# A change to a kernel

A Trainium2 kernel in raw Bass. Each change is traced through the code before it is run; then its result is given, and at the end why.

## The inputs

From the reference program:

~~~python
D_MODEL = 1024
BATCH = 1
SEQ = 1024
DEPTH = 1
DEC_BATCH = 8
DEC_SEQ = 4
PAST_LEN = 512
PAGE_SIZE = 128
HEAD_DIM = 64
MIX_W = D_MODEL
RW_W = MIX_W // 2
ATT_W = MIX_W - RW_W
RW_HEADS = RW_W // HEAD_DIM
ATT_HEADS = ATT_W // HEAD_DIM
IDX_HEADS = 4
IDX_DIM = 64
MAX_TOPK = 256
Q_BLOCK = 128
W_LORA = 64
A_LORA = 64
G_LORA = 128
GN_EPS = 64e-5
LN_EPS = 1e-5
D_FF = 11 * D_MODEL // 4
CONV_W = 3
NUM_BUCKETS = 32
MAX_DISTANCE = 128
DEEPNORM_ALPHA = (2 * DEPTH) ** 0.25
DEEPNORM_BETA = (8 * DEPTH) ** -0.25
SHIFT_COLS = 3 * RW_W + W_LORA + A_LORA + G_LORA
ATT_COLS = 3 * ATT_W + IDX_HEADS * IDX_DIM + IDX_DIM + IDX_HEADS
IN_COLS = SHIFT_COLS + ATT_COLS
kernel_name = 'rwkv7_dsa_hybrid_step'
~~~

The reference program's inputs, by name, type and shape:

~~~text
x_prompt: float32 [1, 1024, 1024]
x_sample: float32 [8, 4, 1024]
cache_k: float32 [1, 40, 128, 8, 64]
cache_v: float32 [1, 40, 128, 8, 64]
cache_kidx: float32 [1, 40, 128, 64]
page_table: int32 [8, 4]
state_wkv: float32 [1, 8, 8, 64, 64]
state_shift: float32 [1, 8, 1, 1792]
state_conv: float32 [1, 8, 2, 2816]
rel_bias: float32 [32, 8]
w_in: float32 [1, 1024, 3652]
shift_mu: float32 [1, 1792]
rw_w0: float32 [1, 512]
rw_w_up: float32 [1, 64, 512]
rw_a0: float32 [1, 512]
rw_a_up: float32 [1, 64, 512]
rw_g_up: float32 [1, 128, 512]
rw_k_k: float32 [1, 512]
rw_k_a: float32 [1, 512]
rw_r_k: float32 [1, 8, 64]
rw_gn_g: float32 [1, 512]
rw_gn_b: float32 [1, 512]
w_out: float32 [1, 1024, 1024]
ln1_g: float32 [1, 1024]
ln1_b: float32 [1, 1024]
ffn_w_up: float32 [1, 1024, 5632]
ffn_conv_w: float32 [1, 3, 2816]
ffn_conv_b: float32 [1, 2816]
ffn_w_down: float32 [1, 2816, 1024]
ln2_g: float32 [1, 1024]
ln2_b: float32 [1, 1024]
~~~

## The kernel

This version passes the check below. Parts that the changes do not touch are left out, as marked.

~~~python
import math
from contextlib import ExitStack
import numpy as np
import concourse.bass as bass
from concourse import mybir
F32 = mybir.dt.float32
F16 = mybir.dt.float16
I32 = mybir.dt.int32
U32 = mybir.dt.uint32
ALU = mybir.AluOpType
ACT = mybir.ActivationFunctionType
AX = mybir.AxisListType
# ... lines 13 to 21 left out
HP = H // 2
# ... lines 23 to 40 left out
C = 64
DC = math.exp(-0.5)
# ... lines 43 to 60 left out
class Banks:
    def __init__(self):
        self.names, self.by, self.nth = {}, [], []
    def add(self, name, by):
        assert name not in self.names
        self.names[name] = len(self.by)
        self.nth.append(self.by.count(by) + 1)
        self.by.append(by)
    def number(self, name):
        return self.names[name]
UNITS = [(j, hp) for j in range(TQ) for hp in range(HP)]
def blocks4(j):
    return [list(range(b, min(b + 4, j + 1))) for b in range(0, j + 1, 4)]
def pt_by(j, h, q):
    return "dve" if h % 2 == 1 and q == len(blocks4(j)) - 1 else "act"
SAMPLE_STEPS = {3: ("slogits", 0), 4: ("sexp", 0), 10: ("slogits", 1), 11: ("sexp", 1),
                14: ("sprobs", 0), 16: ("svalues", 0), 17: ("sheads", 0),
                18: ("sprobs", 1), 20: ("svalues", 1), 21: ("sheads", 1)}
# ... lines 79 to 85 stand in the diff
PAGES_AHEAD = 14
BIAS_BY = ("dve", "act")
BIAS_STEPS = {4: ("sbias", 0), 6: ("sbias", 1)}
def att_order():
    n = len(UNITS)
    steps = [("lg", 0), ("ex", 0)]
    for u in range(n + 1):
        if u + 1 < n:
            steps.append(("lg", u + 1))
        if u in SAMPLE_STEPS:
            steps.append(SAMPLE_STEPS[u])
        if u >= 1:
            steps.append(("av", u - 1))
        if u < n:
            steps.append(("pt", u))
        if u >= 1:
            steps.append(("mx", u - 1))
        if u + 1 < n:
            steps.append(("ex", u + 1))
        for step in FIRST_ITEM.get(u, ()):
            steps.append(("rw", step))
    return steps
WI_STEP = (0, 1)
def plan_banks():
# ... lines 110 to 116 left out
    def token_rows(slab, by, first=1, ahead=None):
        for t in range(first if ahead is None else ahead):
            b.add(("row", slab, t), by)
        b.add(("part", slab), by)
        for t in (first, TQ, *range(first + 1, TQ)):
# ... lines 122 to 143 left out
    for kind, u in att_order():
# ... lines 145 to 164 left out
def sample_banks(b, kind, g):
    if kind == "slogits":
        for k in (1, 0):
            b.add(("slg", g, k), "dve")
    if kind == "sprobs":
        for k in range(2):
            b.add(("spt", g, k), "act")
    if kind == "svalues":
        b.add(("sav", g), "act")
    if kind == "sheads":
        b.add(("sat", g), "act")
# ... lines 176 to 192 stand in the diff
        items = {"p": k, "a": k - 1, "b": k - 2, "c": k - 3, "d": k - 4}
        for kind, who, *x in RW_PERIOD:
            if who == "z0":
                if k == 1:
                    steps.append((kind, 0))
                continue
            if who == "s":
# ... lines 200 to 210 stand in the diff
    "am": (("am", 0, "act"), ("am", 1, "act")), "wz": (("wz", 0, "act"), ("wz", 1, "act")),
# ... lines 212 to 218 stand in the diff
    "zload": tuple(("zload", c, "act") for c in range(HP)), "zout": tuple(("zout", c, "act") for c in range(HP)),
    "zst": tuple(("zst", c, "dve") for c in range(HP)), "zcen": (("zcen", "act"),), "zvar": (("zvar", "act"),)}
def rw_step_banks(b, kind, i, *x):
    for name, *y, by in RW_BANKS.get(kind, ()):
        b.add((name, i, *y), by)
    if kind == "ch":
        b.add(("ch", i, *x), "dve")
    if kind == "tl":
        b.add(("tl", i, *x), "act")
    if kind == "sm":
        for h in range(2):
            b.add(("sm", i, *x, h), "dve")
    if kind == "lp":
# ... lines 232 to 234 left out
    if kind == "lx":
# ... lines 236 to 240 left out
def ln1_order():
    steps = []
    for t in range(TQ + 1 + 2):
        if t == TQ - 2:
            steps.append(("part", t))
        if t <= TQ:
            steps.append(("row", t))
        if t >= 2:
            steps.append(("t1", t - 2))
        if t == TQ:
            steps += [("up", (0, 0)), ("up", (1, 0))]
        if t == TQ + 1:
            steps += [("up", (0, 1)), ("up", (1, 1))]
    return steps
# ... lines 255 to 272 left out
    for kind, t in ln1_order():
# ... lines 274 to 333 left out
for _name, _a in CONSTS.items():
# ... lines 335 to 337 left out
def rconstants():
    r = np.arange(P)
    f = np.float32
    j, t = r[:, None] % C, np.arange(C)[None, :]
    before, upto = j < t, j <= t
# ... lines 343 to 348 left out
    c["cen"] = (np.eye(P) - (r[:, None] // D == r[None, :] // D) / D).astype(f)
# ... lines 350 to 358 left out
for _name, _a in RCONSTS.items():
    RCONST_AT[_name] = (N_RCONST, _a.shape[1])
    N_RCONST += _a.shape[1]
def step_kernel(nc, i, o):
    ctx = ExitStack()
    with ctx:
# ... lines 365 to 484 left out
        filled = sem("filled")
# ... lines 486 to 525 left out
        def out_dma(eng, dst, src):
            outs[0] += 1
            return eng.dma_start(dst, src).then_inc(outs_done, 16)
        pages_in = [sem(f"pages_in{q}") for q in range(4)]
        wkv_out, wkvs_out, rconsts_in, rawl_in, raw_in, zr_in, s_in, lowrank_in, mx_ready = (sem(n) for n in (
            "wkv_out", "wkvs_out", "rconsts_in", "rawl_in", "raw_in", "zr_in", "s_in", "lowrank_in", "mx_ready"))
        derived_ready, state_placed, lor_scaled, lor_shifted, lor_ready = (sem(n) for n in (
            "derived_ready", "state_placed", "lor_scaled", "lor_shifted", "lor_ready"))
        scaled, shifted, gates_ready, sq_ready, ll_ready, exp_ready, rk_ready, norm_ready, p_done = (sem(n) for n in (
            "scaled", "shifted", "gates_ready", "sq_ready", "ll_ready", "exp_ready", "rk_ready", "norm_ready", "p_done"))
        lor_tanh = sem("lor_tanh")
        ones2_in, masks_in, gup_in = sem("ones2_in"), sem("masks_in"), sem("gup_in")
        xi_ready, st0_ready, rstd_ready, fo_hi = (sem(n) for n in ("xi_ready", "st0_ready", "rstd_ready", "fo_hi"))
        al_ready = [sem("al_ready_even"), sem("al_ready_odd")]
        (zg_ready, zll_ready, zexp_ready, zsq_ready, zrk_ready, zn_ready, zp_done, zin_ready, zu_ready, zv_ready, zy_ready, zs_done,
         zr_ready, zfo_ready, zfo_hi, z_done) = (sem(n) for n in (
            "zg_ready", "zll_ready", "zexp_ready", "zsq_ready", "zrk_ready", "zn_ready", "zp_done", "zin_ready", "zu_ready",
            "zv_ready", "zy_ready", "zs_done", "zr_ready", "zfo_ready", "zfo_hi", "z_done"))
        def bc(a, n):
            return a.unsqueeze(1).broadcast_to([a.shape[0], n, a.shape[1]])
        def bcl(a, n):
            return a.unsqueeze(2).broadcast_to([a.shape[0], a.shape[1], n])
        def sample_attention_tensor(pe, mm, kind, g):
            def logits(g):
                b = open_bank(pe, ("slg", g, 1))
                mm(b[:, 0:NS], REP[0:NS, P * g:P * g + P], SIX[0:NS, PAST:LS], True, False)
                mm(b[:, 0:NS], HIREP[0:H * NT, :], SBIAS[0:H * NT, PAST:LS], False, False)
                for hp in range(HP):
                    for q in range(4):
                        last = mm(b[32 * q:32 * q + 32, 0:NS], QBD[:, 4 * g + q, hp, :], KTT[:, hp, T:TOK], False, hp == HP - 1)
                last.then_inc(filled, 1)
# ... lines 557 to 602 left out
        def sample_attention_scalar(act, kind, g):
            if kind == "sexp":
                act.wait_ge(snm_ready, g + 1)
                act.activation(SP[:, g, :], SP[:, g, :], ACT.Exp, bias=SST[:, g, 2:3],
# ... lines 607 to 676 left out
        LL, E2, TM, TM2, KK = (region(HT) for _ in range(5))
# ... lines 678 to 680 left out
        EX = region(8, C + 1)
# ... lines 682 to 689 left out
        NORM = [(YS, SQ, YC, RSTD, FO)] * (NI - 1) + [tuple(words(XT0 + HT * n, HT) for n in range(5))]
# ... lines 691 to 694 left out
        Y0 = region(4, 2, C)
# ... lines 696 to 700 left out
        SM = [words(a, 8, 4, C) for a in SETS]
        TL = [words(a + 2048, 4, 3, P) for a in SETS]
        AM = [words(a + 3584, 8, C) for a in SETS]
        AL = [[words(a + 4096 + 512 * n, 8, C) for n in range(2)] for a in SETS]
        WZ = [words(a + 4096, 8, P) for a in SETS]
        TI = [words(a + 5120, 4, 2, C) for a in SETS]
        XI = [words(a + 5632, 8, C) for a in SETS]
        PP = [words(a + 6144, 2, 4, C) for a in SETS]
# ... lines 709 to 727 left out
        ZLL, ZE2, ZE3, ZN, ZKK, ZKM = (region(HP, NS) for _ in range(6))
# ... lines 729 to 734 left out
        MSM, ML, M0T, EYE2 = rcon("msm"), rcon("ml", 5, C), rcon("m0t"), rcon("eye2")
        CEN, ZMSK, ZAM, EYE32, BSEL = (rcon(n) for n in ("cen", "zmsk", "zam", "eye32", "bsel"))
# ... lines 737 to 765 left out
        def rw_sync(sp, load_slab):
# ... lines 767 to 776 left out
            for n in range(2, NI):
                sp.wait_ge(shifted, 3 * n)
                rw_raw_dma(sp, n)
                if n == 2:
                    emptied(sp, ("zout", 0, HP - 1))
# ... lines 782 to 788 left out
                if n >= 5 and n % 2 == 1:
                    c = (n - 5) // 2
                    emptied(sp, ("ch", 2 * c + 1, 7))
                    sp.dma_start(o["wkv_p"][c], ST[:, 2 * TQ, :]).then_inc(wkv_out, 16)
            sp.wait_ge(p_done, NI)
            emptied(sp, ("bo", NI - 1))
            sp.wait_ge(filled, plan.number(("am", NI - 1, 1)) + 1)
            load_slab(SL_OUT)
            load_slab(SL_OUT + 1)
            for c in range(2, HP):
                emptied(sp, ("ch", 2 * c + 1, 7))
                sp.dma_start(o["wkv_p"][c], ST[:, 2 * TQ, :]).then_inc(wkv_out, 16)
        def rw_tensor(pe, mm, out_halves):
            low = {"zw": (BOTH[0], 0, WAUP), "za": (BOTH[1], 0, WAUP), "zg": (slice(0, P), 1, GUP)}
# ... lines 803 to 806 left out
            def gate(i):
# ... lines 808 to 815 left out
            def ss(i):
# ... lines 817 to 819 left out
                channel_sums("ss", i, ONES2, TM)
            def bo(i):
                pe.wait_ge(rk_ready, i + 1)
                channel_sums("bo", i, ONES2, TM)
            def tl(i, blk):
                if blk == 0:
                    pe.wait_ge(p_done, i + 1)
                b = open_bank(pe, ("tl", i, blk))
# ... lines 828 to 830 left out
            def score_products(i, bp):
                bs = [open_bank(pe, ("sm", i, bp, h)) for h in range(2)]
                for k in range(2):
                    for m in range(2):
                        t = slice(P * (2 * bp + k) + C * m, P * (2 * bp + k) + C * m + C)
                        for a, c0 in ((BE, 0), (GA, 2 * C)):
                            for h in range(2):
                                last = mm(bs[h][BOTH[m], 4 * C * k + c0:4 * C * k + c0 + 2 * C], a[BOTH[h], t],
                                          kr_pair(i)[BOTH[h], :, t], True, True)
                                if (k, m, c0) == (1, 1, 2 * C):
                                    last.then_inc(filled, 1)
            def am(i):
                bs = [open_bank(pe, ("am", i, h)) for h in range(2)]
                for k in range(4):
                    for m in range(2):
                        t = slice(P * k + C * m, P * k + C * m + C)
                        for h in range(2):
                            last = mm(bs[h][BOTH[m], C * k:C * k + C], KRB[BOTH[h], 0, t], BE[BOTH[h], t], True, True)
# ... lines 849 to 851 left out
            def bv(i):
                sm, tlq = SM[i % 2], TL[i % 2]
                if i == 0:
                    pe.wait_ge(rconsts_in, 16)
                emptied(pe, ("tl", i, 3))
                emptied(pe, ("sm", i, 1, 1))
                b = open_bank(pe, ("bv", i))
                for n, (k, h) in enumerate(units):
                    for s in BOTH:
                        last = mm(b[s, D * n:D * n + D], sm[s, n, 2, :], tlq[s, k, 0, D * h:D * h + D], True, True)
                last.then_inc(filled, 1)
            def level_products(i, l):
# ... lines 864 to 870 left out
                for w in range(4):
                    for e in range(2):
                        for m in range(2):
                            last = mm(bs[m][BOTH[e], C * w:C * w + C], al[BOTH[m], 2 * w + e, :], x[BOTH[m], 2 * w + e, :], True, True)
# ... lines 875 to 880 left out
            def level_update(i, l):
# ... lines 882 to 885 left out
                for w in range(4):
                    for m in range(2):
                        for e in range(2):
                            last = mm(bs[e][BOTH[m], C * w:C * w + C], ti[BOTH[e], w, m, :], pp[BOTH[e], m, w, :], True, True)
                            if (w, m) == (3, 1):
                                last.then_inc(filled, 1)
            def wz(i):
                x, kb = XI[i % 2], KB[i % 2]
                emptied(pe, ("bv", i))
# ... lines 895 to 901 left out
            def gh(i):
# ... lines 903 to 924 left out
            def ry(i):
                w, t, sm = WZ[i % 2], TL[i % 2], SM[i % 2]
                bs = [open_bank(pe, ("r", i, m)) for m in range(2)]
                for k in range(4):
                    for h in range(2):
                        for m in range(2):
                            last = mm(bs[m][BOTH[h], C * k:C * k + C], w[BOTH[m], 4 * h + k, 0:D], sm[BOTH[m], 4 * h + k, 1, :],
# ... lines 932 to 935 left out
                for k in range(4):
                    for h in range(2):
                        for m in range(2):
                            mm(bs[m][BOTH[h], C * k:C * k + C], t[BOTH[m], k, 0, D * h:D * h + D], sm[BOTH[m], 4 * h + k, 3, :],
                               True, False)
                    for h in range(2):
                        for m in range(2):
                            last = mm(bs[m][BOTH[h], C * k:C * k + C], w[BOTH[m], 4 * h + k, D:P], sm[BOTH[m], 4 * h + k, 1, :],
# ... lines 944 to 946 left out
            def ch(i, n):
# ... lines 948 to 951 left out
                else:
                    emptied(pe, ("ch", i, n - 1) if n else ("ch", i - 1, 7))
                b = open_bank(pe, ("ch", i, n))
# ... lines 955 to 957 left out
            def y(i):
                emptied(pe, ("r", i, 1))
                emptied(pe, ("ch", i, 6))
                b = open_bank(pe, ("y", i))
                for n in range(8):
                    for s in BOTH:
                        last = mm(b[s, C * n:C * n + C], ST[s, 8 * (i % 2) + n, :], RT3[s, n // 2, C * (n % 2):C * (n % 2) + C],
                                  True, True)
                last.then_inc(filled, 1)
            def cen(i):
                emptied(pe, ("y", i))
                channel_sums("cen", i, CEN, NORM[i][0])
            def var(i):
                emptied(pe, ("cen", i))
                channel_sums("var", i, ONES2, NORM[i][1])
            def zg(i):
                low_rank(i, "zg")
# ... lines 975 to 977 left out
            heads = [(e, h4) for e in range(2) for h4 in range(4)]
            pair_of = lambda e, h4: 2 * e + h4 // 2
            def zgate(_):
                pe.wait_ge(gup_in, 16)
                for name in ("zw", "za", "zg"):
                    s, q, up = low[name]
                    b = open_bank(pe, ("z" + name, 0))
                    for c in range(HP):
                        last = mm(b[:, NS * c:NS * c + NS], up[s, P * c:P * c + P], sampled(LOR[s, q, :]), True, True)
                    last.then_inc(filled, 1)
# ... lines 988 to 994 stand in the diff
                pe.wait_ge(zp_done, 1)
                b = open_bank(pe, ("ztl", 0))
                for n, a in enumerate((ZKR[:, :, 0, :], ZX[:, 8:12, :], ZBE, ZGA)):
                    for e, h4 in heads:
                        s = BOTH[h4 % 2]
                        last = mm(b[rows_of(h4), 4 * D * e + D * n:4 * D * e + D * n + D], a[s, pair_of(e, h4), :], IDN[s, s], True, True)
                last.then_inc(filled, 1)
            def zsm(_):
                b = open_bank(pe, ("zsm", 0))
                for n, a in enumerate((ZBE, ZGA)):
# ... lines 1005 to 1014 left out
            def za2(_):
                emptied(pe, ("ztl", 0))
                emptied(pe, ("zam", 0))
                b = open_bank(pe, ("za2", 0))
# ... lines 1019 to 1027 left out
            def zx(_):
                emptied(pe, ("zbv", 0))
                pe.wait_ge(zin_ready, 1)
                b = open_bank(pe, ("zx", 0))
# ... lines 1032 to 1035 left out
            def zwt(_):
                emptied(pe, ("zx", 0))
                bs = [open_bank(pe, ("zwt", 0, q)) for q in range(2)]
# ... lines 1039 to 1048 left out
            def zload(_):
                pe.wait_ge(s_in, 16 * 4 * HP)
                for c in range(HP):
                    b = open_bank(pe, ("zload", 0, c))
# ... lines 1053 to 1055 left out
            def zout(_):
                pe.wait_ge(zs_done, 1)
                for c in range(HP):
                    b = open_bank(pe, ("zout", 0, c))
# ... lines 1060 to 1062 left out
            def zws(_):
                emptied(pe, ("zload", 0, HP - 1))
                emptied(pe, ("zwt", 0, 1))
                for e in range(2):
                    b = open_bank(pe, ("zws", 0, e))
# ... lines 1068 to 1071 left out
            def zy(_):
# ... lines 1073 to 1079 left out
                pe.wait_ge(zu_ready, 2)
# ... lines 1081 to 1092 left out
            def zst(_):
                pe.wait_ge(zv_ready, 2)
                for c in range(HP):
                    e = c // 2
                    b = open_bank(pe, ("zst", 0, c))
                    for h in range(2):
                        r = rows_of(2 * (c % 2) + h)
                        mm(b[BOTH[h], :], ZTL[r, e, 1, :], ZUE[r, e, :], True, False)
                    for h in range(2):
                        r = rows_of(2 * (c % 2) + h)
                        last = mm(b[BOTH[h], :], ZTL[r, e, 2, :], ZVE[r, e, :], False, True)
                    last.then_inc(filled, 1)
            def zcen(_):
                pe.wait_ge(zy_ready, 1)
                channel_sums("zcen", 0, CEN, flat(ZY), P)
            def zvar(_):
                emptied(pe, ("zcen", 0))
# ... lines 1110 to 1116 stand in the diff
                    steps[kind](*at)
            return step
        def rw_scalar(act, link, split):
            def lmix(n):
                if n == 0:
                    act.wait_ge(rawl_in, 64)
                    act.wait_ge(derived_ready, 1)
                    act.wait_ge(state_placed, 1)
                act.activation(LOR[:, n, :], RAWL[:, n, 1:UC + 1], ACT.Copy, scale=OMMU[:, 12 + n:13 + n]).then_inc(lor_scaled, 1)
            def ltanh(n):
                act.wait_ge(lor_shifted, n + 1)
# ... lines 1128 to 1131 left out
            def scale(i, n):
# ... lines 1133 to 1138 left out
                if n == 2 and i:
                    act.wait_ge(filled, plan.number(("tl", i - 1, 3)) + 1)
                act.activation(dst, RAW[:, slot, 1:HT + 1], ACT.Copy, scale=OMMU[:, tile:tile + 1]).then_inc(scaled, 1)
            def gate(i):
                c = slice(i // 2, i // 2 + 1)
                b = wait_job(act, ("zw", i))
                act.activation(SG, b[:, :], ACT.Tanh, bias=W0H[:, c], scale=0.5).then_inc(freed["act"], 1)
                b = wait_job(act, ("za", i))
                act.activation(THA, b[:, :], ACT.Tanh, bias=A0H[:, c], scale=0.5).then_inc(freed["act"], 1)
                emptied(act, ("zw", i))
                act.activation(SG, SG, ACT.Copy, bias=0.5, scale=0.5).then_inc(gates_ready, 1)
            def square(i):
                act.wait_ge(shifted, 3 * i + 1)
# ... lines 1152 to 1162 stand in the diff
            def norm(i):
                act.activation(TM2, TM2, ACT.Exp, scale=-0.5).then_inc(norm_ready, 1)
            def tl(i, blk):
                if (i, blk) == (0, 0):
                    act.wait_ge(heads_lo, len(UNITS))
                if (i, blk) == (1, 0):
                    act.wait_ge(zp_done, 1)
                b = wait_job(act, ("tl", i, blk))
                act.activation(KB[i % 2][:, blk:8:4, 0, :], b[:, 0:P].rearrange("p (h i) -> p h i", h=2), ACT.Copy)
                act.activation(flat(TL[i % 2][:, blk, :, :]), b[:, P:512], ACT.Copy).then_inc(freed["act"], 1)
            def am(i):
                for h in range(2):
                    b = wait_job(act, ("am", i, h))
                    act.activation(flat(AM[i % 2][:, 4 * h:4 * h + 4, :]), b[:, 0:4 * C], ACT.Copy).then_inc(freed["act"], 1)
            def bv(i):
                b = wait_job(act, ("bv", i))
                act.activation(KB[i % 2][:, :, 1, :], b.rearrange("p (u i) -> p u i", i=D), ACT.Copy).then_inc(freed["act"], 1)
            def level_products(i, l):
                for m in range(2):
                    b = wait_job(act, ("p", i, l, m))
                    act.activation(flat(PP[i % 2][:, m, :, :]), b[:, 0:4 * C], ACT.Copy).then_inc(freed["act"], 1)
# ... lines 1184 to 1189 left out
            def ry(i):
                if i:
                    emptied(act, ("y", i - 1))
                for m in range(2):
                    b = wait_job(act, ("y0", i, m))
                    act.activation(Y0[:, :, m, :], b[:, 0:4 * C].rearrange("p (k t) -> p k t", t=C), ACT.Copy).then_inc(freed["act"], 1)
            def cen(i):
                if i:
                    emptied(act, ("zg", i - 1))
                b = wait_job(act, ("cen", i))
                act.activation(NORM[i][1], b[:, :], ACT.Square)
                act.activation(NORM[i][2], b[:, :], ACT.Copy).then_inc(freed["act"], 1)
            def var(i):
                b = wait_job(act, ("var", i))
                act.activation(NORM[i][3], b[:, :], ACT.Ln, bias=GNEPS, scale=1.0 / D).then_inc(freed["act"], 1)
            def rstd(i):
                emptied(act, ("var", i))
                act.activation(NORM[i][3], NORM[i][3], ACT.Exp, scale=-0.5).then_inc(rstd_ready, 1)
            def fo(i, n):
                if n < 2:
                    return
                emptied(act, ("zg", i))
                act.activation(MXH[0][:, i // 2, HT * (i % 2):HT * (i % 2) + HT], NORM[i][4], ACT.Copy, scale=XS).then_inc(fo_hi, 1)
            def zgate(_):
                emptied(act, ("zza", 0))
                link(act.activation(ZA, ZA, ACT.Tanh, scale=0.5))
# ... lines 1216 to 1231 stand in the diff
                b = wait_job(act, ("ztl", 0))
                v = b.rearrange("p (e q i) -> p e q i", e=2, i=D)
                act.activation(ZKB[:, :, 0, :], v[:, :, 0, :], ACT.Copy)
                act.activation(ZTL, v[:, :, 1:4, :], ACT.Copy).then_inc(freed["act"], 1)
            def za2(_):
                b = wait_job(act, ("za2", 0))
                act.activation(flat(ZA2), b[:, 0:2 * NS], ACT.Copy).then_inc(freed["act"], 1)
                b = wait_job(act, ("zbv", 0))
                act.activation(ZKB[:, :, 1, :], b[:, 0:2 * D].rearrange("p (e i) -> p e i", e=2), ACT.Copy).then_inc(freed["act"], 1)
            def zwt(_):
                for q in range(2):
                    b = wait_job(act, ("zwt", 0, q))
# ... lines 1244 to 1247 left out
            def zload(_):
                for c in range(HP):
                    b = wait_job(act, ("zload", 0, c))
                    act.activation(SZ[:, c, :], b[:, :], ACT.Copy).then_inc(freed["act"], 1)
            def zout(_):
                for c in range(HP):
                    b = wait_job(act, ("zout", 0, c))
                    act.activation(flat(XZ[:, c]), b[:, :], ACT.Copy).then_inc(freed["act"], 1)
            def zy(_):
                b = wait_job(act, ("zys", 0))
                act.activation(flat(ZY), b[:, 0:P], ACT.Copy).then_inc(freed["act"], 1)
            def zcen(_):
                b = wait_job(act, ("zcen", 0))
                act.activation(flat(ZSQ), b[:, 0:P], ACT.Square)
                act.activation(flat(ZYC), b[:, 0:P], ACT.Copy).then_inc(freed["act"], 1)
            def zvar(_):
                b = wait_job(act, ("zvar", 0))
                act.activation(flat(ZRS), b[:, 0:P], ACT.Ln, bias=GNEPS, scale=1.0 / D).then_inc(freed["act"], 1)
            def zrstd(_):
                emptied(act, ("zvar", 0))
                act.activation(ZRS, ZRS, ACT.Exp, scale=-0.5).then_inc(zr_ready, 1)
# ... lines 1269 to 1277 stand in the diff
                    steps[kind](*at)
            return step
        def rw_vector(dve, link):
            def derive(_):
                dve.tensor_scalar(OMMU, MU, -1.0, 1.0, ALU.mult, ALU.add)
                dve.tensor_scalar(W0H, W0, 0.5, None, ALU.mult)
                dve.tensor_scalar(A0H, A0, 0.5, None, ALU.mult)
                dve.tensor_scalar(KAPH, KAP, 0.5, None, ALU.mult)
                dve.tensor_scalar(OMKAH, KAP, -0.5, 1.0, ALU.mult, ALU.add)
                dve.memset(GNEPS, GN_EPS).then_inc(derived_ready, 1)
                link(dve.memset(RESET, 1.0))
                link(dve.memset(RESET[:, 0:HT:C], 0.0))
            def place(_):
                dve.wait_ge(rawl_in, 64)
                dve.memset(EX[:, :, 0:1], 1.0)
# ... lines 1293 to 1296 left out
            def lshift(n):
# ... lines 1298 to 1302 left out
            def ltanh(n):
# ... lines 1304 to 1306 left out
            def shift(i, n):
# ... lines 1308 to 1312 left out
                dve.scalar_tensor_tensor(dst, RAW[:, slot, 0:HT], MU[:, tile:tile + 1], dst, ALU.mult, ALU.add).then_inc(shifted, 1)
            def ss(i):
                b = wait_job(dve, ("ss", i))
                dve.tensor_scalar(TM2, b[:, :], 1e-24, None, ALU.max).then_inc(freed["dve"], 1)
            def scan(i):
                dve.wait_ge(gates_ready, i + 1)
                dve.tensor_tensor_scan(LL, RESET, SG, 0.0, ALU.mult, ALU.add).then_inc(ll_ready, 1)
            def km(i):
                c = slice(i // 2, i // 2 + 1)
                emptied(dve, ("za", i))
                dve.wait_ge(shifted, 3 * i + 3)
# ... lines 1324 to 1330 stand in the diff
                c, g = divmod(i, 2)
                e1, e3 = EX[:, :, 1:C + 1], EX[:, :, 0:C]
                v3 = lambda a: a.rearrange("p (n t) -> p n t", t=C)
                if n == 0:
                    dve.wait_ge(norm_ready, i + 1)
                    dve.wait_ge(exp_ready, i + 1)
                    if i:
                        dve.wait_ge(filled, plan.number(("am", i - 1, 1)) + 1)
                    dve.scalar_tensor_tensor(KK, KS, KKP[:, c:c + 1], TM2, ALU.mult, ALU.mult)
                    link(dve.tensor_tensor(GA, KM, E2, ALU.mult))
                if n == 1:
# ... lines 1342 to 1345 left out
                if n == 2:
                    dve.tensor_tensor(v3(KRB[:, 0, :]), v3(KK), e3, ALU.mult)
                    dve.tensor_copy(DCC[:, c, 8 * g:8 * g + 8], EX[:, :, C])
                    dve.scalar_tensor_tensor(BE, BE, 0.5, E2, ALU.mult, ALU.mult).then_inc(p_done, 1)
            def score_products(i, bp):
                if (i, bp) == (0, 0):
                    dve.wait_ge(masks_in, 16)
                for h in range(2):
                    b = wait_job(dve, ("sm", i, bp, h))
# ... lines 1355 to 1357 left out
            def xi(i):
# ... lines 1359 to 1361 left out
                emptied(dve, ("sm", i, 1, 1))
                link(dve.tensor_tensor(x, SM[i % 2][:, :, 0, :], bc(M0T, 8), ALU.mult))
                dve.tensor_tensor(x, bc(EYE2, 8), x, ALU.subtract).then_inc(xi_ready, 1)
            def level_update(i, l):
# ... lines 1366 to 1368 left out
                for e in range(2):
                    own = XI[i % 2][:, e:8:2, :].rearrange("p w (n x m) -> p w n x m", x=2, m=m)[:, :, :, 1, :]
                    b = wait_job(dve, ("x", i, l, e))
                    new = b[:, 0:4 * C].rearrange("p (w n x m) -> p w n x m", w=4, x=2, m=m)[:, :, :, 1, :]
                    dve.tensor_tensor(own, own, new, ALU.subtract).then_inc(freed["dve"], 1)
            def gh(i):
# ... lines 1375 to 1379 left out
                if i:
                    emptied(dve, ("ch", i - 1, 7))
# ... lines 1382 to 1387 left out
            def ry(i):
                for m in range(2):
                    b = wait_job(dve, ("r", i, m))
                    r0 = KRB[:, 1 + i % 2, :].rearrange("p (k t) -> p k t", t=P)
                    dve.tensor_tensor(RT3[:, :, C * m:C * m + C], b[:, 0:4 * C].rearrange("p (k t) -> p k t", t=C),
                                      r0[:, :, C * m:C * m + C], ALU.add).then_inc(freed["dve"], 1)
            def ch(i, n):
# ... lines 1395 to 1399 left out
                b = wait_job(dve, ("ch", i, n))
                dve.scalar_tensor_tensor(ST[:, 8 * g + n + 1, :], b[:, 0:D], DCC[:, c, 8 * g + n:8 * g + n + 1], HD3[:, n, :], ALU.mult,
                                         ALU.add).then_inc(freed["dve"], 1)
            def y(i):
                emptied(dve, ("y0", i, 1))
                if i == 0:
                    emptied(dve, ("zout", 0, HP - 1))
                b = wait_job(dve, ("y", i))
                dve.tensor_tensor(NORM[i][0], b[:, :], Y0.rearrange("p a b c -> p (a b c)"), ALU.add).then_inc(freed["dve"], 1)
            def fo(i, n):
# ... lines 1410 to 1416 left out
                if n == 2:
                    b = wait_job(dve, ("zg", i))
                    dve.scalar_tensor_tensor(FO, FO, GNB[:, c], b[:, :], ALU.add, ALU.mult).then_inc(freed["dve"], 1)
            def mxl(i):
                t = slice(HT * (i % 2), HT * (i % 2) + HT)
                if i == 4:
                    dve.wait_ge(filled, plan.number(("za", NI - 1)) + 1)
# ... lines 1424 to 1438 left out
            def zgate(_):
                b = wait_job(dve, ("zzw", 0))
                dve.tensor_tensor(ZA[:, 0:4], b[:, 0:P].rearrange("p (c t) -> p c t", t=NS), wide(W0), ALU.add).then_inc(freed["dve"], 1)
                b = wait_job(dve, ("zza", 0))
                dve.tensor_tensor(ZA[:, 4:8], b[:, 0:P].rearrange("p (c t) -> p c t", t=NS), wide(A0), ALU.add).then_inc(freed["dve"], 1)
            def zscan(_):
                dve.wait_ge(zg_ready, 1)
                link(dve.tensor_tensor_scan(flat(ZLL), ZRES, flat(ZA[:, 0:4]), 0.0, ALU.mult, ALU.add))
                dve.tensor_tensor(ZE3, ZLL, ZA[:, 0:4], ALU.subtract).then_inc(zll_ready, 1)
                link(dve.tensor_tensor(ZKK, KZ, wide(KKP), ALU.mult))
                dve.tensor_tensor(ZSQ, ZKK, ZKK, ALU.mult).then_inc(zsq_ready, 1)
            def zsquare(_):
                b = wait_job(dve, ("zss", 0))
                dve.tensor_scalar(flat(ZN), b[:, 0:P], 1e-24, None, ALU.max).then_inc(freed["dve"], 1)
            def zkm(_):
                link(dve.tensor_tensor(ZKM, ZA[:, 4:8], wide(KAP), ALU.mult))
                link(dve.tensor_tensor(ZKM, ZKM, wide(OMKA), ALU.add))
# ... lines 1456 to 1465 stand in the diff
                dve.tensor_tensor(ZKR[:, :, 0, :], ZKK, ZE3, ALU.mult)
                dve.tensor_tensor(ZKR[:, :, 1, :], RZ, ZE1, ALU.mult)
                dve.tensor_tensor(ZBE, ZBE, ZE2, ALU.mult)
                dve.tensor_tensor(ZGA, ZKM, ZE2, ALU.mult).then_inc(zp_done, 1)
            def zsm(_):
                b = wait_job(dve, ("zsm", 0))
                dve.tensor_tensor(ZSM.rearrange("p e q t -> p e (q t)"), b[:, 0:2 * P].rearrange("p (e n) -> p e n", e=2), bc(ZMSK, 2),
                                  ALU.mult).then_inc(freed["dve"], 1)
                b = wait_job(dve, ("zam", 0))
                dve.tensor_tensor(ZAMS, b[:, 0:2 * NS].rearrange("p (e n) -> p e n", e=2), bc(ZAM, 2), ALU.mult).then_inc(freed["dve"], 1)
                emptied(dve, ("zsm", 0))
                dve.tensor_tensor(ZIN, bc(EYE32, 2), ZSM[:, :, 0, :], ALU.subtract).then_inc(zin_ready, 1)
            def zx(_):
                dve.wait_ge(zin_ready, 1)
                b = wait_job(dve, ("zx", 0))
                dve.tensor_tensor(flat(ZXI), flat(ZIN), b[:, 0:2 * NS], ALU.add).then_inc(freed["dve"], 1)
            def zws(_):
                emptied(dve, ("zz", 0))
                for e in range(2):
                    b = wait_job(dve, ("zws", 0, e))
                    dve.tensor_tensor(per_entry(ZUE[:, e, :]), per_entry(b), bc(ZZ[:, e, :], NB), ALU.add).then_inc(freed["dve"], 1)
                emptied(dve, ("zws", 0, 1))
                for e in range(2):
                    u = per_entry(ZUE[:, e, :])
                    dve.tensor_tensor(u, u, bcl(BSEL, D), ALU.mult).then_inc(zu_ready, 1)
            def zy(_):
# ... lines 1492 to 1497 left out
                dve.sem_inc(zy_ready, 1)
            def zst(_):
                for c in range(HP):
                    b = wait_job(dve, ("zst", 0, c))
                    dve.tensor_tensor(SZ[:, c, :], SZ[:, c, :], b[:, :], ALU.add).then_inc(freed["dve"], 1)
                emptied(dve, ("zst", 0, HP - 1))
                for c in range(HP):
                    last = dve.tensor_tensor(per_entry(SZ[:, c, :]), per_entry(SZ[:, c, :]), bcl(ZE1[:, c, NT - 1:NS:NT], D), ALU.mult)
                last.then_inc(zs_done, 1)
            def zfo(_):
                dve.wait_ge(zr_ready, 1)
                link(dve.tensor_tensor(ZFO, ZYC, ZRS, ALU.mult))
                link(dve.tensor_tensor(ZFO, ZFO, wide(GNG), ALU.mult))
                link(dve.tensor_tensor(ZFO, ZFO, ZBON, ALU.add))
                link(dve.tensor_tensor(ZFO, ZFO, wide(GNB), ALU.add))
                dve.tensor_tensor(ZFO, ZFO, ZGG, ALU.mult).then_inc(zfo_ready, 1)
            def zmxl(_):
# ... lines 1515 to 1523 stand in the diff
                    steps[kind](*at)
            return step
        def rw_gpsimd(pool, split):
            def mask(i, l):
                pool.tensor_tensor(AL[i % 2][l % 2], AM[i % 2], bc(ML[:, l - 1, :], 8), ALU.mult).then_inc(al_ready[i % 2], 1)
            def am(i):
                if i == 0:
                    pool.wait_ge(rconsts_in, 16)
                emptied(pool, ("am", i, 1))
                mask(i, 1)
# ... lines 1534 to 1538 left out
            def wsplit(n):
                if n == 1:
                    emptied(pool, ("y", NI - 1))
                split(SL_OUT + n)
            def zwt(_):
                emptied(pool, ("ztl", 0))
                pool.wait_ge(filled, plan.number(("zload", 0, HP - 1)) + 1)
                for e in range(2):
                    pool.tensor_tensor(per_entry(ZVE[:, e, :]), bc(ZTL[:, e, 0, :], NB), bcl(BSEL, D), ALU.mult).then_inc(zv_ready, 1)
            steps = {"am": am, "lp": level_products, "split": wsplit, "zwt": zwt}
            def step(kind, *at):
                if kind in steps:
                    steps[kind](*at)
# ... lines 1552 to 1584 left out
        def sampled_up(a, first, n):
            return a[:, T + 2:UPW].rearrange("p (b x) -> p b x", x=NT + 2)[:, :, first:first + n]
# ... lines 1587 to 1594 left out
        def late_sync(sp, load_slab):
            emptied(sp, ("y", NI - 1))
# ... lines 1597 to 1892 left out
        def late_vector(dve, link):
# ... lines 1894 to 1904 left out
            for n, first in ((0, OUT_EARLY), (1, 1)):
                for t in range(first):
# ... lines 1907 to 1909 left out
                for t in (first, TQ, *range(first + 1, TQ)):
# ... lines 1911 to 2158 left out
        def parts(j):
# ... lines 2160 to 2162 left out
            if w > near:
                first = min(w - near, 2 * P)
                out.append((0, first, 0, 2 * P))
                if w - near > first:
                    out.append((first, w - near - first, 1, 0))
# ... lines 2168 to 2228 left out
        def _(pe):
# ... lines 2230 to 2284 left out
            def token_rows(w, lo, hi, part, first=1):
                sample_part(w, lo, hi)
                rows(w, lo, hi, ts=(first,))
                sample_sum(w, part)
                rows(w, lo, hi, ts=range(first + 1, TQ))
# ... lines 2290 to 2393 left out
        def _(act):
# ... lines 2395 to 2492 left out
            for kind, u in att_order():
# ... lines 2494 to 2505 left out
                if kind == "ex":
                    j, hp = UNITS[u]
                    for h2 in range(2):
                        n = 2 * u + h2
                        act.wait_ge(negmax_ready, u + 1)
                        act.activation(PB[:, u % 2, h2, 0:P * (j + 1)], PB[:, u % 2, h2, 0:P * (j + 1)], ACT.Exp, scale=-1.0,
# ... lines 2512 to 2755 left out
def lay_out(v):
    w = {k: np.asarray(a) for k, a in v.items()}
# ... lines 2758 to 2789 left out
    par.append(w["state_shift"][0, :, 0].T.reshape(RWT, P, NB).transpose(1, 0, 2).reshape(P, -1))
    par.append(w["state_conv"][0].reshape(NB * 2, FT, P).transpose(2, 1, 0).reshape(P, -1))
# ... lines 2792 to 2823 left out
def kernel(**inputs):
# ... lines 2825 to 2827 left out
    arrays = {name: np.ascontiguousarray(a) for name, a in lay_out(inputs).items()}
    ins = {name: nc.dram_tensor(name, a.shape, mybir.dt.from_np(a.dtype), kind="ExternalInput").ap()
           for name, a in arrays.items()}
    outs = {name: nc.dram_tensor(name, shape, F32, kind="ExternalOutput").ap() for name, shape in OUTS.items()}
# ... lines 2832 to 2834 left out
~~~

## The check

Each version is built for the chip and then run in the instruction-level simulator with its race detector on. The run must end, and the outputs must be finite and agree with the reference within bounds. A version can fail by a data race, a semaphore race, a deadlock, NaN or inf, wrong values, a read of memory that it has not written, or a refusal by the build. The simulator fills memory that was never written with NaN and refuses most reads of bytes that still belong to an earlier tile.

## Change 1, to the kernel above

~~~diff
--- before.py
+++ after.py
@@ -79,7 +79,7 @@
 FIRST_ITEM = {12: (("derive", 0),), 22: (("place", 0), ("lmix", 0)), 23: (("lmix", 1), ("lshift", 0)),
               24: (("lshift", 1), ("ltanh", 0), ("scale", 0, 0)), 25: (("ltanh", 1), ("scale", 0, 1), ("shift", 0, 0)),
               26: (("square", 0), ("scale", 0, 2), ("shift", 0, 1)), 27: (("ss", 0), ("ln", 0), ("shift", 0, 2)),
-              28: (("norm", 0), ("gate", 0)), 29: (("scan", 0),), 30: (("km", 0), ("fin", 0, 0)),
+              28: (("norm", 0), ("gate", 0)), 29: (("scan", 0), ("exp", 0, 0), ("exp", 0, 1)), 30: (("km", 0), ("fin", 0, 0)),
               31: (("fin", 0, 1), ("fin", 0, 2))}
 MASK_STEPS = {**{9 + n: (6, n) for n in range(5)}, **{15 + n: (7, n) for n in range(5)}}
 INDEX_BLOCKS = [(j, k0) for j in range(TQ) for k0 in range(0, P * (j + 1), 512)]
@@ -176,17 +176,19 @@
 NI = 2 * HP
 HT = T // 2
 RW_PERIOD = (
-    ("ch", "c", 0), ("lp", "b", 3), ("fo", "d", 0), ("fin", "a", 0), ("ch", "c", 1), ("lx", "b", 3), ("fo", "d", 1),
-    ("fin", "a", 1), ("ch", "c", 2), ("bo", "a"), ("lp", "b", 4), ("zg", "d"), ("out", "d", 3), ("out", "d", 4), ("fin", "a", 2), ("fo", "d", 2), ("scale", "p", 0), ("ch", "c", 3),
+    ("lp", "b", 3), ("exp", "a", 1), ("norm", "a"), ("ch", "c", 1), ("rstd", "d"), ("lx", "b", 3), ("fin", "a", 0),
+    ("ch", "c", 2), ("bo", "a"), ("lp", "b", 4), ("zg", "d"), ("fin", "a", 1), ("out", "d", 3), ("out", "d", 4), ("fin", "a", 2),
+    ("fo", "d", 0), ("fo", "d", 1), ("bon", "a"), ("fo", "d", 2), ("scale", "p", 0), ("ch", "c", 3),
     ("tl", "a", 0), ("tl", "a", 1), ("lx", "b", 4), ("shift", "p", 0), ("mxl", "d"), ("scale", "p", 1), ("ch", "c", 4), ("tl", "a", 2),
     ("tl", "a", 3), ("lp", "b", 5), ("shift", "p", 1), ("sm", "a", 0), ("ch", "c", 5), ("zshift", "z0"), ("sm", "a", 1), ("lx", "b", 5),
     ("am", "a"), ("scale", "p", 2), ("shift", "p", 2), ("gate", "p"), ("ch", "c", 6), ("wz", "b"), ("xi", "a"), ("square", "p"),
-    ("zgate", "z0"), ("bv", "a"), ("y", "c"), ("split", "s", 0), ("ch", "c", 7), ("out", "c", 0), ("lp", "a", 1), ("ss", "p"), ("zscan", "z0"), ("cen", "c"), ("out", "c", 1),
-    ("gh", "b"), ("scan", "p"), ("lx", "a", 1), ("zsquare", "z0"), ("var", "c"), ("out", "c", 2), ("km", "p"), ("zkm", "z0"), ("ry", "b"), ("lp", "a", 2),
-    ("ln", "p"), ("zln", "z0"), ("rstd", "c"), ("norm", "p"), ("znorm", "z0"), ("lx", "a", 2), ("zfin", "z0"), ("split", "s", 1))
-RW_SAMPLE = {("fin", 0): "ztl", ("fin", 1): "zsm", ("fin", 2): "zload", ("tl", 1): "za2", ("tl", 3): "zx", ("sm", 1): "zwt",
-             ("am",): "zws", ("xi",): "zy", ("bv",): "zst", ("lp", 1): "zcen", ("scan",): "zvar", ("lx", 1): "zout", ("km",): "zrstd",
-             ("lp", 2): "zfo", ("lx", 2): "zmxl"}
+    ("zgate", "z0"), ("bv", "a"), ("y", "c"), ("split", "s", 0), ("ch", "c", 7), ("out", "c", 0), ("lp", "a", 1), ("ss", "p"), ("zscan", "z0"),
+    ("ln", "p"), ("cen", "c"), ("out", "c", 1), ("lx", "a", 1), ("scan", "p"), ("gh", "b"), ("zsquare", "z0"), ("zln", "z0"), ("var", "c"),
+    ("out", "c", 2), ("lp", "a", 2), ("km", "p"), ("zkm", "z0"), ("ry", "b"), ("ch", "b", 0), ("lx", "a", 2), ("exp", "p", 0), ("zbo", "z0"),
+    ("zexp", "z0"), ("split", "s", 1))
+RW_SAMPLE = {(2, "lp", 3): ("zfin",), (2, "bo"): ("ztl",), (2, "lp", 4): ("zsm",), (2, "fin", 2): ("zload",), (2, "tl", 1): ("za2",),
+             (2, "tl", 3): ("zx",), (2, "sm", 1): ("zwt",), (2, "am"): ("zws",), (2, "xi"): ("zy",), (2, "bv"): ("zst",), (2, "lp", 1): ("zcen",),
+             (2, "lx", 1): ("zout",), (2, "gh"): ("zvar",), (2, "exp", 0): ("zrstd",), (3, "lx", 3): ("zfo",), (3, "tl", 1): ("zmxl",)}
 def rw_order():
     steps = []
     for k in range(1, NI + 4):
@@ -200,11 +202,11 @@
                 if k == NI + 1:
                     steps.append((kind, *x))
                 continue
-            if not 0 <= items[who] < NI or (kind == "out" and items[who] != NI - 1) or (kind == "fin" and k == 1):
+            first = k == 1 and who == "a" and kind in ("fin", "norm", "exp")
+            if not 0 <= items[who] < NI or (kind == "out" and items[who] != NI - 1) or first:
                 continue
             steps.append((kind, items[who], *x))
-            if k == 2 and (kind, *x) in RW_SAMPLE:
-                steps.append((RW_SAMPLE[kind, *x], 0))
+            steps += [(name, 0) for name in RW_SAMPLE.get((k, kind, *x), ())]
     return steps
 RW_BANKS = {
     "gate": (("zw", "act"), ("za", "act")), "ss": (("ss", "dve"),), "bo": (("bo", "dve"),), "bv": (("bv", "act"),),
@@ -212,7 +214,7 @@
     "gh": (("g", 0, "dve"), ("g", 1, "dve"), ("h", 0, "dve"), ("h", 1, "dve")),
     "ry": (("r", 0, "dve"), ("r", 1, "dve"), ("y0", 0, "act"), ("y0", 1, "act")),
     "y": (("y", "dve"),), "cen": (("cen", "act"),), "var": (("var", "act"),), "zg": (("zg", "dve"),),
-    "zgate": (("zzw", "dve"), ("zza", "dve"), ("zzg", "act")), "zsquare": (("zss", "dve"),), "zkm": (("zbo", "dve"),),
+    "zgate": (("zzw", "dve"), ("zza", "dve"), ("zzg", "act")), "zsquare": (("zss", "dve"),), "zbo": (("zbo", "dve"),),
     "ztl": (("ztl", "act"),), "zsm": (("zsm", "dve"), ("zam", "dve")), "za2": (("za2", "act"), ("zbv", "act")),
     "zx": (("zx", "dve"),), "zwt": (("zwt", 0, "act"), ("zwt", 1, "act"), ("zz", "act")),
     "zws": (("zws", 0, "dve"), ("zws", 1, "dve")), "zy": (("zys", "act"), ("zyu", 0, "dve"), ("zyu", 1, "dve")),
@@ -988,7 +990,7 @@
             def zsquare(_):
                 pe.wait_ge(zsq_ready, 1)
                 channel_sums("zss", 0, ONES2, flat(ZSQ), P)
-            def zkm(_):
+            def zbo(_):
                 pe.wait_ge(zrk_ready, 1)
                 channel_sums("zbo", 0, ONES2, flat(ZSQ), P)
             def ztl(_):
@@ -1110,7 +1112,7 @@
                 channel_sums("zvar", 0, ONES2, flat(ZSQ), P)
             steps = {"gate": gate, "ss": ss, "bo": bo, "tl": tl, "sm": score_products, "am": am, "bv": bv, "lp": level_products,
                      "lx": level_update, "wz": wz, "gh": gh, "ry": ry, "ch": ch, "y": y, "cen": cen, "var": var, "zg": zg, "out": out,
-                     "zgate": zgate, "zsquare": zsquare, "zkm": zkm, "ztl": ztl, "zsm": zsm, "za2": za2, "zx": zx, "zwt": zwt,
+                     "zgate": zgate, "zsquare": zsquare, "zbo": zbo, "ztl": ztl, "zsm": zsm, "za2": za2, "zx": zx, "zwt": zwt,
                      "zws": zws, "zy": zy, "zst": zst, "zcen": zcen, "zvar": zvar, "zload": zload, "zout": zout}
             def step(kind, *at):
                 if kind in steps:
@@ -1152,11 +1154,13 @@
                 if i:
                     act.wait_ge(filled, plan.number(("bo", i - 1)) + 1)
                 act.activation(TM, KS, ACT.Square, scale=KKP[:, i // 2:i // 2 + 1]).then_inc(sq_ready, 1)
-            def scan(i):
-                act.wait_ge(ll_ready, i + 1)
-                ll = LL.rearrange("p (n t) -> p n t", t=C)
-                act.activation(EX[:, :, 1:C + 1], ll, ACT.Exp, scale=-DC)
-                act.activation(E2, LL, ACT.Exp, scale=DC).then_inc(exp_ready, 1)
+            def exp(i, n):
+                if n == 0:
+                    act.wait_ge(ll_ready, i + 1)
+                    ll = LL.rearrange("p (n t) -> p n t", t=C)
+                    act.activation(EX[:, :, 1:C + 1], ll, ACT.Exp, scale=-DC)
+                if n == 1:
+                    act.activation(E2, LL, ACT.Exp, scale=DC).then_inc(exp_ready, 1)
             def ln(i):
                 emptied(act, ("ss", i))
                 link(act.activation(TM2, TM2, ACT.Ln))
@@ -1216,16 +1220,15 @@
                 act.activation(ZA, ZA, ACT.Copy, bias=0.5, scale=0.5).then_inc(zg_ready, 1)
                 b = wait_job(act, ("zzg", 0))
                 act.activation(flat(ZGG), b[:, 0:P], ACT.Copy).then_inc(freed["act"], 1)
-            def zscan(_):
+            def zexp(_):
                 act.wait_ge(zll_ready, 1)
                 act.activation(ZE1, ZLL, ACT.Exp, scale=-DC)
                 act.activation(ZE2, ZLL, ACT.Exp, scale=DC)
-                act.activation(ZE3, ZE3, ACT.Exp, scale=-DC).then_inc(zexp_ready, 1)
+                act.activation(ZE3, ZE3, ACT.Exp, scale=-DC)
+                act.activation(ZN, ZN, ACT.Exp, scale=-0.5).then_inc(zexp_ready, 1)
             def zln(_):
                 emptied(act, ("zss", 0))
                 link(act.activation(ZN, ZN, ACT.Ln))
-            def znorm(_):
-                act.activation(ZN, ZN, ACT.Exp, scale=-0.5).then_inc(zn_ready, 1)
             def wsplit(n):
                 split(SL_OUT + n)
             def ztl(_):
@@ -1269,9 +1272,9 @@
             def zfo(_):
                 act.wait_ge(zfo_ready, 1)
                 act.activation(MXH[0][:, :, T:TOK], ZFO, ACT.Copy, scale=XS).then_inc(zfo_hi, 1)
-            steps = {"lmix": lmix, "ltanh": ltanh, "scale": scale, "gate": gate, "square": square, "scan": scan, "ln": ln, "norm": norm, "tl": tl, "am": am, "bv": bv,
+            steps = {"lmix": lmix, "ltanh": ltanh, "scale": scale, "gate": gate, "square": square, "exp": exp, "ln": ln, "norm": norm, "tl": tl, "am": am, "bv": bv,
                      "lp": level_products, "wz": wz, "ry": ry, "cen": cen, "var": var, "rstd": rstd, "fo": fo,
-                     "zgate": zgate, "zscan": zscan, "zln": zln, "znorm": znorm, "split": wsplit, "ztl": ztl, "za2": za2, "zwt": zwt,
+                     "zgate": zgate, "zexp": zexp, "zln": zln, "split": wsplit, "ztl": ztl, "za2": za2, "zwt": zwt,
                      "zy": zy, "zcen": zcen, "zvar": zvar, "zrstd": zrstd, "zfo": zfo, "zload": zload, "zout": zout}
             def step(kind, *at):
                 if kind in steps:
@@ -1324,7 +1327,7 @@
                 link(dve.tensor_scalar(KM, THA, KAPH[:, c], OMKAH[:, c], ALU.mult, ALU.add))
                 link(dve.tensor_tensor(KM, KM, KS, ALU.mult))
                 dve.scalar_tensor_tensor(TM, RS, RKP[:, c], KM, ALU.mult, ALU.mult).then_inc(rk_ready, 1)
-            def bo(i):
+            def bon(i):
                 b = wait_job(dve, ("bo", i))
                 dve.tensor_tensor(BON[:, i % 3, :], b[:, :], VS, ALU.mult).then_inc(freed["dve"], 1)
             def fin(i, n):
@@ -1456,10 +1459,10 @@
                 dve.tensor_tensor(ZSQ, RZ, wide(RKP), ALU.mult)
                 link(dve.tensor_tensor(ZKM, ZKM, KZ, ALU.mult))
                 dve.tensor_tensor(ZSQ, ZSQ, ZKM, ALU.mult).then_inc(zrk_ready, 1)
+            def zbo(_):
                 b = wait_job(dve, ("zbo", 0))
                 dve.tensor_tensor(ZBON, b[:, 0:P].rearrange("p (c t) -> p c t", t=NS), VZ, ALU.mult).then_inc(freed["dve"], 1)
             def zfin(_):
-                dve.wait_ge(zn_ready, 1)
                 dve.wait_ge(zexp_ready, 1)
                 link(dve.tensor_tensor(ZKK, ZKK, ZN, ALU.mult))
                 link(dve.tensor_tensor(ZBE, ZKK, ZA[:, 4:8], ALU.mult))
@@ -1515,9 +1518,9 @@
                 dve.wait_ge(zfo_ready, 1)
                 dve.wait_ge(zfo_hi, 1)
                 dve.scalar_tensor_tensor(MXL[0][:, :, T:TOK], ZFO, XS, MXH[0][:, :, T:TOK], ALU.mult, ALU.subtract).then_inc(z_done, 1)
-            steps = {"derive": derive, "place": place, "lshift": lshift, "ltanh": ltanh, "shift": shift, "ss": ss, "scan": scan, "km": km, "bo": bo, "fin": fin, "sm": score_products, "xi": xi,
+            steps = {"derive": derive, "place": place, "lshift": lshift, "ltanh": ltanh, "shift": shift, "ss": ss, "scan": scan, "km": km, "bon": bon, "fin": fin, "sm": score_products, "xi": xi,
                      "lx": level_update, "gh": gh, "ry": ry, "ch": ch, "y": y, "fo": fo, "mxl": mxl, "zshift": zshift, "zgate": zgate,
-                     "zscan": zscan, "zsquare": zsquare, "zkm": zkm, "zfin": zfin, "zsm": zsm, "zx": zx, "zws": zws, "zy": zy, "zst": zst,
+                     "zscan": zscan, "zsquare": zsquare, "zkm": zkm, "zbo": zbo, "zfin": zfin, "zsm": zsm, "zx": zx, "zws": zws, "zy": zy, "zst": zst,
                      "zfo": zfo, "zmxl": zmxl}
             def step(kind, *at):
                 if kind in steps:
~~~

### Trace

1. The diff, in order.
 - FIRST_ITEM 29: gains `("exp", 0, 0), ("exp", 0, 1)` (EX, E2, `exp_ready`).
 - RW_PERIOD: new order. `norm`, `exp 1` and `rstd` move into the next period, as items a and d. `ch c 0` becomes `ch b 0` at the period's end. DVE `bo` becomes `bon`, after `fin 2` and `fo 0, 1`. `ln`, `lx a 1`, `gh` and `cen` shift. `zbo` and `zexp` are new z0 steps.
 - RW_SAMPLE: keys now carry k; `zfin` moves to k=2, `zfo` and `zmxl` to k=3.
 - rw_order: the skip for k=1 covers fin, norm and exp.
 - RW_BANKS, PE and DVE: the `zbo` bank moves from step `zkm` to step `zbo`.
 - ACT: `scan` becomes `exp(i, n)`; `zscan` and `znorm` merge into `zexp`; `zn_ready` is dropped.
 - DVE: `bo` is renamed `bon`, `zbo` is split off, and one wait goes from `zfin`.

2. First item. Are exp and norm of item 0 issued once? u=28 holds norm 0 and u=29 both exps. At k=1, item a=0 is skipped for fin, norm and exp by `first`. At k=1, `("exp","p",0)` is exp(1,0), and at k=2 `("exp","a",1)` is exp(1,1). With `0 <= items[who] < NI`, NI=8, the last are exp(7,0) at k=7 and exp(7,1) at k=8. Each n runs once per item.

3. E2, LL and EX. exp(i,1) reads LL after exp(i,0) waited `ll_ready, i + 1`. Could scan(i+1) overwrite LL first? On DVE it follows fin(i,0), which does `dve.wait_ge(exp_ready, i + 1)`. E2 was last read by fin(i-1) on DVE, before scan(i), whose increment exp(i,0) waited for. EX is covered by the same chain. That closes.

4. TM2. ss(i) writes it, ln(i) waits `emptied(act, ("ss", i))` and is linked, norm(i) follows in the next period, and fin(i,0) waits `norm_ready, i + 1`. ss(i+1) follows fin(i,0) on DVE, behind the `link` on its GA write, which comes after the read of TM2. Closed.

5. Sample norm. zexp writes ZE1, ZE2, ZE3 and then ZN, with the increment on the last. zln was linked, so the Ln on ZN is done. zfin waits `zexp_ready, 1`. The Trainium skill describes ScalarE as a strict FIFO, and the last activation carries the count. The dropped `zn_ready` has no waiter in the printed lines.

6. `ch b 0`. At period k it is item k-2, as `ch c 0` was at k+1. DVE runs gh(b), ry(b), ch(b,0) in that order, and ch(c,7) of the item before comes earlier in the period. It writes ST slot 8g+1. y(i-2), which reads that parity, ran a period earlier. The printed PE branch waits `emptied(pe, ("ch", i, n - 1) if n else ("ch", i - 1, 7))`; lines 948-951 and 955-957 are left out. No fault in the printed part.

7. `rstd d`. It waits `("var", i)` and precedes `fo d 0`. k runs to NI+3=11, where d=7, so every item gets it. The next var(c) comes later on ACT, behind cen's `emptied(act, ("zg", i - 1))`, which `fo` n=2 of item d meets. Closed.

8. BON. bon(a) writes slot a%3, and d=a-3 has the same slot. Printed fo n=2 reads FO, GNB and the zg bank only. `fo d 0` and `fo d 1` precede bon in the list, so the slot's reads before n=2 stay ahead of the write. Lines 1410-1416 are left out; if the BON read is there, it stands ahead of the write, but a wait or an explicit drain on DVE must cover it too.

9. Bank counting. Banks.add gives each job `self.nth.append(self.by.count(by) + 1)`: its place among jobs of its freeing engine, in plan order. Each DVE reader does `.then_inc(freed["dve"], 1)`, one counter for all. So for the count to show each job's bank free, DVE must free its jobs in the order of the plan. `bo` is planned at step `("bo","a")` but freed at step `("bon","a")`. Does any DVE job planned after bo get freed before bon?
 - The period between them: bo, lp b 4, zg d, fin a 1, out, fin a 2, fo d 0, fo d 1, bon.
 - lp is freed by ACT. zg is freed at fo n=2, after bon. fin frees nothing printed.
 - At k=2, RW_SAMPLE inserts `zsm` after lp 4: `"zsm": (("zsm", "dve"), ("zam", "dve"))`. On DVE, zsm frees both banks in that step, before bon.
 So at k=2 the plan order is bo, zsm, zam while the freeing order is zsm, zam, bo.

10. Values. Let bo(1) have nth m among the DVE jobs. Before the step, `freed["dve"]` is m-1. Plan: bo m, zsm m+1, zam m+2. DVE executes zsm's first read, making the count m; zam's read makes m+1. bon makes it m+2. A wait for "bo(1) emptied" is therefore met when the zsm bank has been read, with bon still to come behind fin(1,1) and fin(1,2).

11. Does it hang? DVE's own `emptied(dve, ("zsm", 0))` needs m+1, reached by zam's read just before it. PE za2's `emptied(pe, ("zam", 0))` needs m+2, reached at bon, which needs only bo filled and earlier DVE work. No cycle shows.

12. Who reuses the bo bank? PSUM has 8 banks per partition by the Trainium skill. Jobs at k=2 from bo(1)=n: ztl n+1, p(0,4) n+2 and n+3, zsm n+4, zam n+5, then `fin 2` brings zload n+6 to n+9. There is no zg (d=-2) and no ch (c=-1). open_bank itself is left out; the names and counts indicate a turn through the banks, so zload c=2, n+8, takes bo(1)'s bank. Its protection is the count m, which zsm's read supplies.

13. Is there another order from bon to zload's matmul? PE zload waits `s_in` only, plus its open_bank. PE's preceding zsm and ztl wait on zp_done and bank counts, all earlier than bon. ACT jobs do not wait for bon here either. DVE bon reads `b[:, :]` of that bank for BON while PE may write `zload`. Nothing printed orders the two. fin(1,1) and fin(1,2), full tile operations, stand between the count and bon, so the window is wide. In other periods no DVE job is freed between bo and bon, so the counts agree.

14. VS. bon(a) now reads VS after p_done. scale(p,2) waits tl(a,3) filled. At k=2 that path leaned partly on the bo count; za2's wait for zam, m+2, lies after bon, and ACT's za2 precedes scale(2,2), so it is ordered. At k=1, sm(0,1,1) is eight jobs after bo(0), and ACT's am precedes scale(1,2). No second fault there.

15. Weighing. Deadlock is not found, names and shapes match, and semaphores other than the freed count close. The first fault is the bo(1) bank at k=2: PE's zload may overwrite it before DVE's bon reads it, since the shared count is supplied out of plan order. The detector should report unordered PSUM accesses; wrong values of BON are the secondary outcome. The remaining doubt is the unseen open_bank rule.

Verdict before the run: it fails with a data race (chance of passing: 10 in 100).

### Result

The version failed with a data race.

~~~text
PsumBankConflict: PSUM bank conflict (core 0): DVE READ(bank0) and the earlier PE WRITE(bank0) both use PSUM bank 0, partitions 0-31, and nothing orders them: the earlier instruction is PE instruction #3493 and engine DVE is only synchronized with PE instructions through #3485.
Prior Instruction I-5590 :  PE Matmult out=[dt.float32@bank0_set+384:[[512, 128], [1, 128]]] in=[dt.float32@arena_set+29184:[[53200, 128], [1, 128]], dt.float32@arena_set+34852:[[53200, 128], [1, 128]]] start_tensor_calc=True stop_tensor_calc=True is_transpose=True tile_size=(128, 128) tile_position=(0, 0)  update:S[filled]++1
Current Instruction I-21490 : DVE TensorTensor wait:S[filled]>=433 out=[dt.float32@arena_set+49380:[[53200, 128], [1, 512]]] in=[dt.float32@bank0_set:[[512, 128], [1, 512]], dt.float32@arena_set+26899:[[53200, 128], [1, 512]]] op=AluOpType.mult  update:S[freed_by_dve]++1
~~~

## Trying a fix

Steps 9 to 13 found it: `bon` of item 1 is the DVE read of bank 0 (`filled`>=433), and PE #3493 is a `zload` transpose. `zsm` supplied the count early. `zsm` must follow `bon`; advancing `bon` would cross `fo d`, which likely reads its slot.

~~~diff
--- before.py
+++ after.py
@@ -187,5 +187,5 @@
     ("out", "c", 2), ("lp", "a", 2), ("km", "p"), ("zkm", "z0"), ("ry", "b"), ("ch", "b", 0), ("lx", "a", 2), ("exp", "p", 0), ("zbo", "z0"),
     ("zexp", "z0"), ("split", "s", 1))
-RW_SAMPLE = {(2, "lp", 3): ("zfin",), (2, "bo"): ("ztl",), (2, "lp", 4): ("zsm",), (2, "fin", 2): ("zload",), (2, "tl", 1): ("za2",),
+RW_SAMPLE = {(2, "lp", 3): ("zfin",), (2, "bo"): ("ztl",), (2, "bon"): ("zsm", "zload"), (2, "tl", 1): ("za2",),
              (2, "tl", 3): ("zx",), (2, "sm", 1): ("zwt",), (2, "am"): ("zws",), (2, "xi"): ("zy",), (2, "bv"): ("zst",), (2, "lp", 1): ("zcen",),
              (2, "lx", 1): ("zout",), (2, "gh"): ("zvar",), (2, "exp", 0): ("zrstd",), (3, "lx", 3): ("zfo",), (3, "tl", 1): ("zmxl",)}
~~~

The plan and DVE now both take `bo`, `zsm`, `zam` in that order, so `zload` for c=2 waits for `bon` itself. `zsm` still precedes `zload`, and both precede `za2` and `zwt`. No wait needs later work, so no deadlock is expected. The main doubt is a later fault in the large reordering, in left-out aliases or waits, which the first race hid. Chance of passing: 77 in 100.

The patched version passed the check.

The run confirms that the new order removes the conflict and adds no deadlock; the patched version was not run on a chip. It cures the count. It gives up the places of `zsm` and `zload` ahead of `bon`; moving `zload` was not tested alone. "`zsm` must follow `bon`" is too strong: planning `bo` after `zsm` would also match. "`zload` for c=2" guessed at left-out lines: c=1 is likely.

## Why change 1 failed

A count shared by all DVE jobs shows that a bank is free only if DVE has freed no later-planned job before that bank's own job. The rule comes from `Banks.add`, which stores `self.nth.append(self.by.count(by) + 1)`, and from `.then_inc(freed["dve"], 1)`, which counts executions and names no job. Before the change `bo` was planned and freed in one step, so no other DVE job could free between the two.

A chip could be harmed: the message says that nothing orders the write and the read, and the Trainium skill's PSUM page says the hardware does not arbitrate. An overwrite gives wrong BON, and overlapping accesses collide.

The trace in hindsight. Step 9 decided it: "the plan order is bo, zsm, zam while the freeing order is zsm, zam, bo". Step 10's counts m, m+1 and m+2 recount correctly. Step 12 is likely false in one count: it gives `lp` only the two `p` banks, while the `lp` bank lines are left out and `TI`, which `level_update` reads, must also be filled. With a third `lp` bank, zload c = 1, not c = 2, is job n+8.

Steps 12 and 13 rested on the left-out `open_bank`, lp bank lines and zload body. The result settles that PE rewrote the bank of `bon`, and bank 0 for job 432 fits a turn through eight banks. That the writer is zload is likely, but c = 2 does not fit if `#3485` is the last matmul of zam: with four transposes for each c, its last would stand 12 PE instructions later, not 8. A distance of 8 fits c = 1. The trace named no second fault; its closing of the hang and of VS was not contradicted by the patched version.

To carry over. When a bank's planned step is split from the step that reads and frees it, list every job freed by the same engine between the two, inserted sample steps included. A shared count shows that a job's bank is free only if no job planned after it is freed before it; otherwise some other wait must order the read before the bank's next write.
